# A change to a kernel

A Trainium2 kernel in raw Bass. Each change is traced through the code before it is run; then its result is given, and at the end why.

## The inputs

From the reference program:

~~~python
D_MODEL = 2048
BATCH = 1
SEQ = 256
DEPTH = 2
HEAD_DIM = 128
ATTN_HEADS = 12
ATTN_WIDTH = ATTN_HEADS * HEAD_DIM
DILATION_PATTERNS = ((128, 1), (512, 4), (2048, 16))
ATTN_BLOCK = 128
CONV_WIDTH = 1536
CONV_KERNEL = 3
RET_HEADS = 12
RET_HEAD_DIM = 128
RET_WIDTH = RET_HEADS * RET_HEAD_DIM
RET_CHUNK = 128
ROPE_BASE = 10000.0
NORM_EPS = 1e-6
IN_WIDTHS = (ATTN_WIDTH, ATTN_WIDTH, ATTN_WIDTH, ATTN_WIDTH,
             CONV_WIDTH, CONV_WIDTH, CONV_WIDTH, CONV_WIDTH,
             RET_WIDTH, RET_WIDTH, RET_WIDTH, RET_WIDTH,
             D_MODEL, D_MODEL, D_MODEL)
N_IN = sum(IN_WIDTHS)
kernel_name = "hybrid_dilated_conv_retention_gated_merge"
_drawn_inputs = setup_inputs
def setup_inputs(seed: int = 0) -> dict:
    key = jax.random.key(seed)
    ks = jax.random.split(key, 11)
    f32 = jnp.float32
    x = jax.random.normal(ks[0], (BATCH, SEQ, D_MODEL), f32)
    pre_norm_g = 1.0 + 0.1 * jax.random.normal(ks[1], (DEPTH, D_MODEL), f32)
    post_norm_g = 1.0 + 0.1 * jax.random.normal(ks[2], (DEPTH, D_MODEL), f32)
    w_in = jax.random.normal(ks[3], (DEPTH, D_MODEL, N_IN), f32) * (D_MODEL ** -0.5)
    conv_w = jax.random.normal(ks[4], (DEPTH, CONV_KERNEL, CONV_WIDTH), f32) * (CONV_KERNEL ** -0.5)
    conv_b = 0.02 * jax.random.normal(ks[5], (DEPTH, CONV_WIDTH), f32)
    w_branch_a = jax.random.normal(ks[6], (DEPTH, ATTN_WIDTH, D_MODEL), f32) * (ATTN_WIDTH ** -0.5)
    w_branch_c = jax.random.normal(ks[7], (DEPTH, CONV_WIDTH, D_MODEL), f32) * (CONV_WIDTH ** -0.5)
    w_branch_r = jax.random.normal(ks[8], (DEPTH, RET_WIDTH, D_MODEL), f32) * (RET_WIDTH ** -0.5)
    w_out = jax.random.normal(ks[9], (DEPTH, D_MODEL, D_MODEL), f32) * (D_MODEL ** -0.5)
    return {"x": x, "pre_norm_g": pre_norm_g, "post_norm_g": post_norm_g, "w_in": w_in,
            "conv_w": conv_w, "conv_b": conv_b, "w_branch_a": w_branch_a,
            "w_branch_c": w_branch_c, "w_branch_r": w_branch_r, "w_out": w_out}
def setup_inputs(seed=0):
    import zlib
    import numpy as np
    out = dict(_drawn_inputs(seed))
    spreads = {}
    factors = {'conv_b': 3.398}
    for name, (base, spread) in spreads.items():
        noise = np.random.default_rng([zlib.crc32(name.encode()), seed]).standard_normal(out[name].shape)
        drawn = base * np.exp(spread * noise) if base else spread * noise
        out[name] = __import__('jax').numpy.asarray(drawn.astype(out[name].dtype))
    for name, factor in factors.items():
        out[name] = (out[name] * factor).astype(out[name].dtype)
    return out
~~~

## The kernel

This version passes the check below. Parts that the changes do not touch are left out, as marked.

~~~python
import math
from contextlib import ExitStack
import numpy as np
import concourse.bass as bass
from concourse import mybir
F32 = mybir.dt.float32
F32R = mybir.dt.float32r
ALU = mybir.AluOpType
ACT = mybir.ActivationFunctionType
AX_X = mybir.AxisListType.X
P = 128
DEPTH = 2
D_MODEL = 2048
SEQ = 256
TILES = SEQ // P
WIDTH = 1536
HEADS = WIDTH // P
DILATIONS = ((128, 1), (512, 4), (2048, 16))
ROPE_BASE = 10000.0
EPS = 1e-6
COLS = 512
HPB = COLS // P
GROUPS = WIDTH // COLS
OUT_BLOCKS = D_MODEL // COLS
KT = D_MODEL // P
KT_MIX = WIDTH // P
CHUNK = 4
HALF = 2
RAW_SLOTS = 4
SPLIT_SLOTS = 4
SIDE_BANKS = 4
MIXERS = ("attention", "conv", "retention")
SECTION = {"attention": {"q": 0, "k": 1, "v": 2, "z": 3},
           "conv": {"u": 4, "b": 5, "c": 6, "z": 7},
           "retention": {"q": 8, "k": 9, "v": 10, "z": 11}}
ROLES = {"attention": "vqkz", "conv": "ucbz", "retention": "vqkz"}
GATES_AT = 12 * GROUPS
STEPS = {"attention": HPB + HPB // 2,
         "conv": 0,
         "retention": HPB + HPB // 2}
X_STEPS = TILES * KT // HPB
MERGE_TURNED = 2
MERGE_STEPS = TILES * (OUT_BLOCKS - MERGE_TURNED)
CONST_PARTS = (("ident", P), ("log_count", 3 * P), ("causal", 3 * P), ("cos", TILES * 64),
               ("sin", TILES * 64), ("neg_sin", TILES * 64), ("gamma_q", TILES * HEADS),
               ("gamma_v", TILES * HEADS))
CONST_AT, CONST_COLS = {}, 0
# ... lines 48 to 50 left out
PARAM_COLS = KT + 4 * KT_MIX
# ... lines 52 to 65 left out
BLOCKS = layer_blocks()
NBLOCKS = len(BLOCKS)
FIRST_HALF = [0]
for _b in BLOCKS:
    FIRST_HALF.append(FIRST_HALF[-1] + _b[2] // HALF)
HALVES = FIRST_HALF[-1]
CHUNKS = HALVES * HALF // CHUNK
BLOCK_OF = [n for n, _b in enumerate(BLOCKS) for _ in range(_b[2] // HALF)]
PAIRED = 2
PAIR_CHUNKS = PAIRED * KT // CHUNK
CROSSED = PAIRED * CHUNK // HALF
FINE = 3
def chunk_of(l, h):
    if l == 0 and h < CROSSED:
        return h % PAIRED, h // PAIRED
    return divmod(h, CHUNK // HALF)
def place(l, h):
    n = BLOCK_OF[h]
    if l > 0 or h >= PAIR_CHUNKS * CHUNK // HALF:
        return n, HALF * (h - FIRST_HALF[n])
    i, part = chunk_of(l, h)
    return i % PAIRED, CHUNK * (i // PAIRED) + HALF * part
CHUNK_LIST = [(n, c) for n, _b in enumerate(BLOCKS) for c in range(_b[2] // CHUNK)]
PAIRED_LIST = [(i % PAIRED, i // PAIRED) for i in range(PAIR_CHUNKS)] + CHUNK_LIST[PAIR_CHUNKS:]
PER_BLOCK_GROUP = len(ROLES["attention"])
MIXER_BLOCKS = PER_BLOCK_GROUP * GROUPS + 2 * OUT_BLOCKS
AHEAD = SPLIT_SLOTS
def split_before(j):
    return [0] if j == 0 else [2 * j - 1, 2 * j]
X_HALVES = 2 * OUT_BLOCKS - 1
EARLY = SPLIT_SLOTS
LAST = NBLOCKS - 1
X_ORDER = ((0, 0), (0, 1), (1, 0), (1, 1), (0, 2), (1, 2), (0, 3), (1, 3))
XT_PARTS = ((0, 1), (1, 2)) + tuple((k, k + HALF) for k in range(HALF, KT, HALF))
XT_BEHIND = {2: 1, 3: 2}
PIECES = 3
WARM = 4
FILL = 3
def first_block(mixer, g):
    return MIXER_BLOCKS * MIXERS.index(mixer) + PER_BLOCK_GROUP * g
def step0(mixer, g):
    before = X_STEPS
    for m in MIXERS[:MIXERS.index(mixer)]:
        before += GROUPS * STEPS[m]
    return before + g * STEPS[mixer]
MERGE_STEP0 = step0("retention", GROUPS)
SIDE_STEPS = MERGE_STEP0 + MERGE_STEPS
assert NBLOCKS % 2 == 0 and SIDE_STEPS % SIDE_BANKS == 0
assert HALVES % SPLIT_SLOTS == 0 and CHUNKS % RAW_SLOTS == 0
B = KT // HALF
SQ = 32
QUADS = P // SQ
TURNS = ((0, 3), (3, 6), (6, 9), (9, 12), (12, 14), (14, 16))
def due(table, offset=0):
    out = {}
    for mixer, whats in table.items():
        for g in range(GROUPS):
            for what, at in whats:
                out.setdefault(FIRST_HALF[first_block(mixer, g)] + at + offset, []).append((what, mixer, g))
    return out
def pieces(what, at):
    return [(what + str(i), at + i) for i in range(len(TURNS))]
PE_DUE = due({
# ... lines 129 to 131 left out
ACT_DUE = due({
# ... lines 133 to 135 left out
DVE_DUE = due({
# ... lines 137 to 142 left out
EVICT_DUE = {FIRST_HALF[n + 1] - 1 + AHEAD: n for n in range(NBLOCKS - 1)}
VALUES_LATE = 4
for _n in [first_block("attention", g) for g in range(1, GROUPS)] + [first_block("conv", 0)]:
    EVICT_DUE[FIRST_HALF[_n + 1] - 1 + AHEAD + VALUES_LATE] = EVICT_DUE.pop(FIRST_HALF[_n + 1] - 1 + AHEAD)
SQUARES_FROM = B + 3
X_AFTER = {5: (0, 1), 6: (2, 3)}
EVICT_DUE[SQUARES_FROM + OUT_BLOCKS + 2] = EVICT_DUE.pop(FIRST_HALF[1] - 1 + AHEAD)
MERGE_BLOCK0 = first_block("retention", GROUPS) + OUT_BLOCKS
MERGE_AT = [FIRST_HALF[MERGE_BLOCK0 + j + 1] for j in range(OUT_BLOCKS)]
MERGE_DUE = {MERGE_AT[j] + 2: j for j in range(MERGE_TURNED, OUT_BLOCKS)}
MERGE_DRAIN_DUE = {h + AHEAD: j for h, j in MERGE_DUE.items()}
MERGE_TURN_DUE = {MERGE_AT[j] + i + AHEAD: (j, i) for j in range(MERGE_TURNED) for i in range(len(TURNS))}
MERGE_LEAD_DUE = {MERGE_AT[j] + len(TURNS) + AHEAD: j for j in range(MERGE_TURNED)}
MERGE_TRAIL_DUE = {h + 1: j for h, j in MERGE_LEAD_DUE.items()}
RESIDUAL_DUE = FIRST_HALF[MERGE_BLOCK0 + OUT_BLOCKS] + AHEAD + 1
def build(nc, x, xT, w_in, w_attention, w_conv, w_retention, w_out, post_g, params, consts, out):
# ... lines 159 to 167 left out
    with ExitStack() as ctx:
        def sb(name, shape, dt=F32):
            return ctx.enter_context(nc.sbuf_tensor(name, shape, dt))
        def sem(name):
            return ctx.enter_context(nc.semaphore(name))
# ... lines 173 to 175 left out
        hT_lead = sb("hT_lead", [P, KT, SEQ], F32R)
        hT_trail = sb("hT_trail", [P, KT, SEQ], F32R)
# ... lines 178 to 185 left out
        z_sb = sb("z_sb", [P, TILES, COLS])
        qT = sb("qT", [P, HPB, SEQ])
        kT = sb("kT", [P, HPB, SEQ])
        prodT = sb("prodT", [P, HPB, 2 + SEQ])
        probs = sb("probs", [P, HPB, 3 * P])
        probsT = sb("probsT", [P, HPB, 3 * P])
# ... lines 192 to 195 left out
        ps = [ctx.enter_context(nc.psum_tensor(f"ps{i}", [P, COLS], F32)) for i in range(8)]
        def const(name):
            a, b = CONST_AT[name]
            return cst[:, a:b]
        ident = const("ident")
# ... lines 201 to 204 left out
        def pre_gain(l, k):
            return par_all[:, l * PARAM_COLS + k:l * PARAM_COLS + k + 1]
        def tap(l, i, ch):
            at = l * PARAM_COLS + KT + i * KT_MIX + ch
            return par_all[:, at:at + 1]
        def conv_bias(l, ch):
            return tap(l, 3, ch)
# ... lines 212 to 224 left out
        side_ready = sem("side_ready")
        drained = [sem(f"drained{i}") for i in range(SIDE_BANKS)]
# ... lines 227 to 266 left out
        out_lead = sem("out_lead")
        merged_ready = sem("merged_ready")
        merged_turned = sem("merged_turned")
        merged_trail = sem("merged_trail")
# ... lines 271 to 277 left out
        def chunk_landed(l, i):
            return raw_in[i % RAW_SLOTS], l * (16 * CHUNKS // RAW_SLOTS) + 16 * (i // RAW_SLOTS + 1)
        def done_half(l, h):
            return half_done, l * HALVES + (SPLIT_SLOTS + h + 1)
        def done_block(l, n):
            if l == 0 and n < PAIRED:
                return done_half(l, max(h for h in range(FIRST_HALF[PAIRED]) if place(l, h)[0] == n))
            return done_half(l, FIRST_HALF[n + 1] - 1)
        def moved_out(l, n):
            return evicted[n % 2], l * (TILES * NBLOCKS // 2) + TILES * (n // 2 + 2)
        def bank_free(l, n):
            return evicted[n % 2], l * (TILES * NBLOCKS // 2) + TILES * (n // 2 + 1)
        def step_no(l, m):
            return l * SIDE_STEPS + m - X_STEPS
        def step_ready(l, m):
            return side_ready, step_no(l, m) + 1
        def step_drained(l, m):
            return drained[m % SIDE_BANKS], step_no(l, m) // SIDE_BANKS + 2
        def side_bank_free(l, m):
            return drained[m % SIDE_BANKS], step_no(l, m) // SIDE_BANKS + 1
        def x_no(t, j):
            return X_ORDER.index((t, j))
        def x_added(l, t, j):
            return x_new[j], (l - 1) * TILES + t + 1
        def y_in_place(l, t, j):
            n = LAST - OUT_BLOCKS + 1 + j
            return evicted[n % 2], l * (TILES * NBLOCKS // 2) + TILES * (n // 2 + 1) + t + 1
        def count(semaphore, per_layer):
            return lambda l, n: (semaphore, l * per_layer + n)
# ... lines 307 to 311 left out
        def turned(l, what, mixer, g):
            if what == "probs":
                return probs_turned, len(TURNS) * (l * GROUPS + g + 1)
            if what == "prod":
                return prod_turned, len(TURNS) * (l * GROUPS + g + 1)
            if what == "z":
                return z_turned, len(TURNS) * (l * 3 * GROUPS + group_no[mixer, g] + 1)
            i = GROUPS * (mixer == "retention") + g
            return {"q": q_turned, "k": k_turned}[what], len(TURNS) * (l * 2 * GROUPS + i + 1)
        def merge_step(j, t):
            return MERGE_STEP0 + TILES * (j - MERGE_TURNED) + t
        def lead_no(mixer, g, t):
            return TILES * group_no[mixer, g] + t + 1
        def merge_lead_no(j, t):
            return TILES * 3 * GROUPS + TILES * j + t + 1
        def bank(n, t):
            return ps[2 * (n % 2) + t]
        def side(m):
            return ps[4 + m % SIDE_BANKS]
        def tok(t):
            return slice(t * P, (t + 1) * P)
        def head(h):
            return slice(h * P, (h + 1) * P)
        def out_source(mixer, t):
            return heads4(work2[:, t, :]) if mixer == "conv" else zT(mixer)[:, :, tok(t)]
        def zT(mixer):
            return qT if mixer == "conv" else kT
        def heads4(ap):
            return ap.rearrange("p (h c) -> p h c", h=HPB)
# ... lines 341 to 343 left out
            def xT_load(part):
                a, b = XT_PARTS[part]
                if part in XT_BEHIND:
                    sp.wait_ge(xT_in[XT_BEHIND[part]], 16)
                sp.dma_start(xT_sb[:, a:b, :], xT[:, a:b, :]).then_inc(xT_in[part], 16)
            def raw_load(l, name, tiles, col, c, a, b, i, done):
                sp.dma_start(
                    raw[:, i % RAW_SLOTS, a * COLS:b * COLS].rearrange("p (k n) -> p k n", k=b - a),
                    weights[name][:, l * tiles + c * CHUNK + a:l * tiles + c * CHUNK + b, col:col + COLS],
                ).then_inc(done, 16)
# ... lines 354 to 394 left out
            def wait(semaphore, value):
                pool.wait_ge(semaphore, value)
                pool.sem_inc(pool_passed, 1)
            def rstd(src, mean_sem, mean_value, dst, width, n):
                pool.tensor_scalar(dst, src, 1.0 / width, EPS, ALU.mult, ALU.add).then_inc(mean_sem, 1)
                pool.wait_ge(mean_sem, mean_value)
                return pool.tensor_tensor(dst, dst, exponent[:, 0:n], ALU.pow)
# ... lines 402 to 425 left out
        def _(pe):
            def transposes(l, m, sources):
                pe.wait_ge(*side_bank_free(l, m))
                for i, s in enumerate(sources):
                    last = pe.transpose(side(m)[:, head(i)], s, ident)
                last.then_inc(side_ready, 1)
            def side_steps(l, what, mixer, g):
                m = step0(mixer, g)
                n0 = first_block(mixer, g)
                if what == "scores":
                    pe.wait_ge(*turned(l, "q", mixer, g))
                    pe.wait_ge(*turned(l, "k", mixer, g))
                    for h in range(HPB):
                        s = m + h
                        pe.wait_ge(*side_bank_free(l, s))
                        if mixer == "attention":
                            pe.matmul(side(s)[:, 0:P], qT[:, h, 0:P], kT[:, h, 0:P], start=True, stop=True)
                            pe.matmul(side(s)[:, P:3 * P], qT[:, h, P:SEQ], kT[:, h, :],
                                      start=True, stop=True).then_inc(side_ready, 1)
                        else:
                            pe.matmul(side(s)[:, 0:SEQ], kT[:, h, 0:P], qT[:, h, :], start=True, stop=True)
                            pe.matmul(side(s)[:, SEQ:3 * P], kT[:, h, P:SEQ], qT[:, h, P:SEQ],
                                      start=True, stop=True).then_inc(side_ready, 1)
                elif what == "values":
                    pe.wait_ge(*moved_out(l, n0))
                    s0 = m + STEPS[mixer] - HPB // 2
                    if mixer == "attention":
                        pe.wait_ge(*turned(l, "probs", mixer, g))
                    else:
                        for i in range(HPB):
                            pe.wait_ge(*step_drained(l, s0 - HPB + i))
                    for i in range(HPB // 2):
                        pe.wait_ge(*side_bank_free(l, s0 + i))
                        for hh in range(2):
                            h = 2 * i + hh
                            o = side(s0 + i)[:, 2 * hh * P:(2 * hh + 2) * P]
                            pe.matmul(o[:, 0:P], probsT[:, h, 0:P], v_sb[:, 0, head(h)], start=True, stop=True)
                            pe.matmul(o[:, P:2 * P], probsT[:, h, P:2 * P], v_sb[:, 0, head(h)],
                                      start=True, stop=False)
                            last = pe.matmul(o[:, P:2 * P], probsT[:, h, 2 * P:3 * P], v_sb[:, 1, head(h)],
                                             start=False, stop=True)
                        last.then_inc(side_ready, 1)
            def wait_stationary(l, n, k, tiles):
                kind, mixer, _role, j = BLOCKS[n][3]
                if n == 0 and l == 0:
# ... lines 471 to 477 left out
                elif kind == "out" and j == 0 and k % HPB == 0 and k // HPB < MERGE_TURNED:
                    pe.wait_ge(merged_trail, TILES * (MERGE_TURNED * l + k // HPB + 1))
                elif kind == "out" and j == 0 and k % HPB == 0:
                    for t in range(TILES):
                        pe.wait_ge(*step_drained(l, merge_step(k // HPB, t)))
            def multiply(l, h, tiles=(0, 1)):
                n, k0 = place(l, h)
                kind = BLOCKS[n][3][0]
                lead, trail = (oT_lead, oT_trail) if kind == "branch" else (hT_lead, hT_trail)
                slot = h % SPLIT_SLOTS
                wait_stationary(l, n, k0, tiles)
                if k0 == 0 and tiles[0] == 0:
                    pe.wait_ge(*bank_free(l, n))
                if l == 0 and h < FINE:
                    pe.wait_ge(first_trail, h + 1)
                else:
                    pe.wait_ge(trail_ready, l * HALVES + (2 * RAW_SLOTS + h + 1))
                for i in range(HALF):
                    if l == 0 and (n == 0 or h < FINE) and i > 0:
                        if n == 0:
                            wait_stationary(l, n, k0 + i, tiles)
                        pe.wait_ge(trail_ready, 2 * RAW_SLOTS + h + 1)
                    k = k0 + i
                    wl = w_lead[:, slot, i * COLS:(i + 1) * COLS]
                    wt = w_trail[:, slot, i * COLS:(i + 1) * COLS]
                    for t in tiles:
                        acc = bank(n, t)[:, :]
                        pe.matmul(acc, lead[:, k, tok(t)], wl, start=(k == 0), stop=False)
                        pe.matmul(acc, lead[:, k, tok(t)], wt, start=False, stop=False)
                        last = pe.matmul(acc, trail[:, k, tok(t)], wl, start=False,
                                         stop=(k == BLOCKS[n][2] - 1))
                if tiles[-1] == TILES - 1:
                    last.then_inc(half_done, 1)
                elif h == HALVES - 1:
                    last.then_inc(early_done, 1)
            def x_step(l, t, j):
                pe.wait_ge(*x_added(l, t, j))
                transposes(l, x_no(t, j), [gates[:, t, head(HPB * j + i)] for i in range(HPB)])
            def warm(times):
                for _ in range(times):
                    pe.matmul(side(SIDE_BANKS - 1)[:, 0:SEQ], kT[:, 0, 0:P], kT[:, 0, :], start=True, stop=True)
            pe.wait_ge(cleared, 1)
            warm(WARM)
            for l in range(DEPTH):
                for h in range(HALVES - EARLY):
                    if l > 0 and h < EARLY:
                        continue
                    multiply(l, h)
                    if l == 0 and h == 0:
                        warm(FILL)
                    for what, mixer, g in PE_DUE.get(h, []):
                        side_steps(l, what, mixer, g)
                    if h in MERGE_DUE:
# ... lines 531 to 533 left out
                        for t in range(TILES):
                            transposes(l, merge_step(j, t),
                                       [merged[:, t, head(HPB * j + i)] for i in range(HPB)])
                for h in range(HALVES - EARLY, HALVES):
                    multiply(l, h, (0,))
                if l + 1 == DEPTH:
                    for h in range(HALVES - EARLY, HALVES):
# ... lines 541 to 547 left out
                multiply(l, HALVES - 1, (1,))
                multiply(l + 1, 0, (0,))
                multiply(l + 1, 1, (0,))
                multiply(l + 1, 2, (0,))
                x_step(l + 1, 1, 0)
                multiply(l + 1, 3, (0,))
                x_step(l + 1, 1, 1)
                for h, (t, j) in enumerate(X_ORDER[EARLY:]):
# ... lines 556 to 558 left out
        def _(act):
# ... lines 560 to 607 left out
            def square_y(l, n, t):
                j = BLOCKS[n][3][3]
                act.activation(z_sb[:, t, :], bank(n, t)[:, :], ACT.Square, scale=D_MODEL ** -0.5,
                               accum_out=y_ssq[t][:, j:j + 1]).then_inc(y_squared, 1)
            def lead_of_step(l, s, dst):
                act.wait_ge(*step_ready(l, s))
                act.activation(dst, heads4(side(s)[:, :]), ACT.Copy).then_inc(out_lead, 1)
            def side_work(l, what, mixer, g):
                m = step0(mixer, g)
                if what == "exp":
                    act.wait_ge(neg_max_ready, l * GROUPS + (g + 1))
                    for h in range(HPB):
                        for t, cols in ((0, slice(0, P)), (1, slice(P, 3 * P))):
                            c = TILES * h + t
                            last = act.activation(probs[:, h, cols], probs[:, h, cols], ACT.Exp,
                                                  bias=neg_max[:, c:c + 1], accum_out=row_sum[:, c:c + 1])
                        last.then_inc(exp_ready, 1)
                elif what == "square":
                    s0 = m + STEPS[mixer] - HPB // 2
                    for i in range(HPB // 2):
                        act.wait_ge(*step_drained(l, s0 + i))
                    act.activation(q_sb[:, :, :].rearrange("p a c -> p (a c)"),
                                   ret_o.rearrange("p h t e -> p (h t e)"), ACT.Square).then_inc(o_squared, 1)
                elif what == "out":
                    if mixer != "conv":
                        act.wait_ge(*turned(l, "z", mixer, g))
                    for t in range(TILES):
                        dst = oT_lead[:, HPB * g:HPB * (g + 1), tok(t)]
                        if mixer == "conv":
                            act.wait_ge(conv_product, l * (TILES * GROUPS) + TILES * g + t + 1)
                        act.activation(dst, out_source(mixer, t), ACT.Copy).then_inc(out_lead, 1)
            def x_lead_of(l, t, j):
                m = x_no(t, j)
                act.wait_ge(*step_ready(l, m))
                for i in range(HPB):
                    k = HPB * j + i
                    last = act.activation(hT_lead[:, k, tok(t)], side(m)[:, head(i)], ACT.Copy,
                                          scale=pre_gain(l, k))
                last.then_inc(x_lead, 1)
            def xT_lead_of(k):
                for part, (a, _b) in enumerate(XT_PARTS):
                    if k == a:
                        act.wait_ge(xT_in[part], 16)
                act.activation(hT_lead[:, k, :], xT_sb[:, k, :], ACT.Copy,
                               scale=pre_gain(0, k)).then_inc(xT_lead, 1)
# ... lines 653 to 656 left out
            for l in range(DEPTH):
# ... lines 658 to 683 left out
                for h in range(X_HALVES if l else 1, HALVES + AHEAD):
# ... lines 685 to 712 left out
                    if h in MERGE_LEAD_DUE:
                        j = MERGE_LEAD_DUE[h]
                        act.wait_ge(merged_turned, len(TURNS) * (MERGE_TURNED * l + j + 1))
                        for t in range(TILES):
                            act.activation(hT_lead[:, HPB * j:HPB * (j + 1), tok(t)], (kT, qT)[j][:, :, tok(t)],
                                           ACT.Copy).then_inc(out_lead, 1)
                    if h in MERGE_DRAIN_DUE:
                        j = MERGE_DRAIN_DUE[h]
# ... lines 721 to 731 left out
        def _(dve):
            def split_trail(l, h):
                i, part = chunk_of(l, h)
                part = part * HALF * COLS
                s = h % SPLIT_SLOTS
                if l == 0 and h < FINE:
                    for k in range(HALF):
                        cols = slice(k * COLS, (k + 1) * COLS)
                        if k < HALF - 1:
                            dve.wait_ge(first_lead, h + 1)
                        else:
                            dve.wait_ge(lead_ready, h + 1)
                        dve.tensor_tensor(w_trail[:, s, cols], raw[:, i, part + k * COLS:part + (k + 1) * COLS],
                                          w_lead[:, s, cols].bitcast(F32),
                                          ALU.subtract).then_inc(trail_ready if k == HALF - 1 else first_trail, 1)
                    return
                dve.wait_ge(lead_ready, l * HALVES + (h + 1))
                dve.tensor_tensor(w_trail[:, s, :], raw[:, i % RAW_SLOTS, part:part + HALF * COLS],
                                  w_lead[:, s, :].bitcast(F32), ALU.subtract).then_inc(trail_ready, 1)
# ... lines 751 to 815 left out
            def gain_y(l, n, t):
                j = BLOCKS[n][3][3]
                cols = slice(COLS * j, COLS * (j + 1))
                dve.tensor_tensor(merged[:, t, cols], bank(n, t)[:, :], post_gain[:, cols],
                                  ALU.mult).then_inc(evicted[n % 2], 1)
            def mean_y(l, t):
                dve.wait_ge(y_squared, l * (TILES * OUT_BLOCKS) + TILES * (OUT_BLOCKS - 1) + t + 1)
                dve.tensor_reduce(y_sum[:, t:t + 1], y_ssq[t], AX_X, ALU.add).then_inc(y_sum_ready, 1)
            def trail_of_step(l, s, lead_count, lead, dst):
                dve.wait_ge(*lead_steps(l, lead_count))
                dve.tensor_tensor(dst, heads4(side(s)[:, :]), lead.bitcast(F32),
                                  ALU.subtract).then_inc(drained[s % SIDE_BANKS], 1)
            def side_work(l, what, mixer, g):
                m = step0(mixer, g)
                n0 = first_block(mixer, g)
                if what[:-1] in ("q", "k", "prod", "probs", "z"):
                    turn(l, what[:-1], mixer, g, int(what[-1]))
                elif what == "scores":
                    for h in range(HPB):
                        s = m + h
                        dve.wait_ge(*step_ready(l, s))
                        if mixer == "attention":
                            dve.scalar_tensor_tensor(probs[:, h, :], side(s)[:, 0:3 * P], P ** -0.5,
                                                     const("log_count"), ALU.mult, ALU.add).then_inc(drained[s % SIDE_BANKS], 1)
                        else:
                            dve.tensor_tensor(probsT[:, h, :], side(s)[:, 0:3 * P], const("causal"),
                                              ALU.mult).then_inc(drained[s % SIDE_BANKS], 1)
                    if mixer == "attention":
                        for h in range(HPB):
                            dve.wait_ge(*step_drained(l, m + h))
                        by_tile = neg_max.rearrange("p (h t) -> p h t", t=TILES)
                        dve.tensor_reduce(by_tile[:, :, 0], probs[:, :, 0:P], AX_X, ALU.max, negate=True)
                        dve.tensor_reduce(by_tile[:, :, 1], probs[:, :, P:3 * P], AX_X, ALU.max,
                                          negate=True).then_inc(neg_max_ready, 1)
                elif what == "sums":
                    dve.wait_ge(exp_ready, l * (HPB * GROUPS) + HPB * (g + 1))
                    dve.reciprocal(row_inv, row_sum).then_inc(inv_ready, 1)
                elif what == "values" and mixer == "attention":
# ... lines 854 to 856 left out
                    for i in range(HPB // 2):
                        dve.wait_ge(*step_ready(l, s0 + i))
                        for hh in range(2):
                            for t in range(TILES):
                                h = 2 * i + hh
                                last = dve.scalar_tensor_tensor(
                                    z_sb[:, t, head(h)], side(s0 + i)[:, head(2 * hh + t)],
                                    row_inv[:, TILES * h + t:TILES * h + t + 1], z_sb[:, t, head(h)],
                                    ALU.mult, ALU.mult)
                        last.then_inc(drained[(s0 + i) % SIDE_BANKS], 1)
                elif what == "values":
                    s0 = m + STEPS[mixer] - HPB // 2
                    for i in range(HPB // 2):
                        h = HPB * g + 2 * i
                        gq = gamma_q[:, h:h + 2, :].unsqueeze(3).to_broadcast((P, 2, TILES, P))
                        dve.wait_ge(*step_ready(l, s0 + i))
                        dve.tensor_tensor(ret_o[:, 2 * i:2 * i + 2, :, :],
                                          side(s0 + i)[:, :].rearrange("p (h t e) -> p h t e", h=2, t=TILES), gq,
                                          ALU.mult).then_inc(drained[(s0 + i) % SIDE_BANKS], 1)
                elif what == "norm":
                    dve.wait_ge(o_squared, l * GROUPS + (g + 1))
                    dve.tensor_reduce(o_ssq, q_sb[:, :, :].rearrange("p a (b e) -> p (a b) e", e=P), AX_X,
                                      ALU.add).then_inc(o_ssq_ready, 1)
                elif what == "gate" and mixer == "retention":
                    dve.wait_ge(o_rstd_ready, l * GROUPS + (g + 1))
# ... lines 882 to 923 left out
            def square_of(ap, row, col, inner):
                rows = ap[SQ * row:SQ * (row + 1)].rearrange("p a (b x) -> p a b x", b=inner)
                return rows[:, :, :, SQ * col:SQ * (col + 1)]
            def turn(l, what, mixer, g, piece):
# ... lines 928 to 953 left out
                for n in range(a, b):
# ... lines 955 to 961 left out
                    last = dve.transpose(turned_to[:, :, :, SQ * i:SQ * (i + 1)], rows[:, :, :, SQ * j:SQ * (j + 1)])
                last.then_inc(done, 1)
            def x_trail_of(l, t, j):
                m = x_no(t, j)
                dve.wait_ge(x_lead, (l - 1) * X_STEPS + (m + 1))
                for i in range(HPB):
                    k = HPB * j + i
                    last = dve.scalar_tensor_tensor(hT_trail[:, k, tok(t)], side(m)[:, head(i)],
                                                    pre_gain(l, k), hT_lead[:, k, tok(t)].bitcast(F32),
                                                    ALU.mult, ALU.subtract)
                last.then_inc(drained[m % SIDE_BANKS], 1)
            dve.sem_inc(trail_ready, 2 * RAW_SLOTS)
            dve.sem_inc(half_done, SPLIT_SLOTS)
            for e in evicted:
                dve.sem_inc(e, TILES)
            for d in drained:
                dve.sem_inc(d, 1)
            dve.memset(kT[:, 0, :], 0.0).then_inc(cleared, 1)
            dve.wait_ge(zeroed, 2 + TILES)
            dve.wait_ge(params_in, 16)
            def xT_trail_of(k):
                dve.wait_ge(xT_lead, k + 1)
                dve.scalar_tensor_tensor(hT_trail[:, k, :], xT_sb[:, k, :], pre_gain(0, k),
                                         hT_lead[:, k, :].bitcast(F32), ALU.mult, ALU.subtract).then_inc(xT_trail, 1)
            def add_y(l, t, j):
                cols = slice(COLS * j, COLS * (j + 1))
                dve.wait_ge(y_rstd_ready, TILES * l + t + 1)
                dve.wait_ge(residual_in[j], 16 * (l + 2))
                dve.wait_ge(*y_in_place(l, t, j))
                dve.scalar_tensor_tensor(gates[:, t, cols], merged[:, t, cols], y_rstd[:, t:t + 1],
                                         gates[:, t, cols], ALU.mult, ALU.add).then_inc(x_new[j], 1)
            for l in range(DEPTH):
# ... lines 994 to 1000 left out
                else:
# ... lines 1002 to 1005 left out
                    split_trail(l, 0)
                    x_trail_of(l, 0, 0)
                    split_trail(l, 1)
                    mean_y(l - 1, 1)
                    x_trail_of(l, 0, 1)
                    split_trail(l, 2)
                    add_y(l - 1, 1, 0)
                    split_trail(l, 3)
# ... lines 1014 to 1028 left out
                for h in range(X_HALVES if l else 1, HALVES + AHEAD):
# ... lines 1030 to 1042 left out
                    if h in MERGE_TURN_DUE:
                        j, piece = MERGE_TURN_DUE[h]
                        if piece == 0:
                            dve.wait_ge(*merged_tiles(l, TILES * (OUT_BLOCKS + j + 1)))
                            dve.wait_ge(out_trail, TILES * GROUPS * len(MIXERS) * (l + 1))
                        a, b = TURNS[piece]
                        for n in range(a, b):
                            last = dve.transpose(
                                square_of((kT, qT)[j], n % QUADS, n // QUADS, TILES),
                                square_of(merged[:, :, COLS * j:COLS * (j + 1)], n // QUADS, n % QUADS, HPB)
                                .rearrange("p t h x -> p h t x"))
                        last.then_inc(merged_turned, 1)
                    if h in MERGE_TRAIL_DUE:
                        j = MERGE_TRAIL_DUE[h]
                        for t in range(TILES):
                            lead = hT_lead[:, HPB * j:HPB * (j + 1), tok(t)]
                            dve.wait_ge(*lead_steps(l, merge_lead_no(j, t)))
                            dve.tensor_tensor(hT_trail[:, HPB * j:HPB * (j + 1), tok(t)], (kT, qT)[j][:, :, tok(t)],
                                              lead.bitcast(F32), ALU.subtract).then_inc(merged_trail, 1)
                    if h in MERGE_DRAIN_DUE:
                        j = MERGE_DRAIN_DUE[h]
                        for t in range(TILES):
                            trail_of_step(l, merge_step(j, t), merge_lead_no(j, t),
                                          hT_lead[:, HPB * j:HPB * (j + 1), tok(t)],
                                          hT_trail[:, HPB * j:HPB * (j + 1), tok(t)])
            for t in range(TILES):
                mean_y(DEPTH - 1, t)
                gain_y(DEPTH - 1, LAST, t)
                for j in range(OUT_BLOCKS):
# ... lines 1072 to 1077 left out
    log_count = np.where(held > 0, np.log(np.maximum(held, 1.0)), -1e30)
    causal = (tk >= tq).astype(np.float64)
# ... lines 1080 to 1095 left out
def kernel(x, pre_norm_g, post_norm_g, w_in, conv_w, conv_b, w_branch_a, w_branch_c, w_branch_r, w_out):
    import concourse.bacc as bacc
    from concourse.bass_utils import run_bass_kernel_spmd
    def by_channel(a):
        a = np.asarray(a)
        return a.reshape(DEPTH, -1, P).transpose(2, 0, 1)
# ... lines 1102 to 1112 left out
    aps = [nc.dram_tensor(k, v.shape, mybir.dt.from_np(v.dtype), kind="ExternalInput").ap()
           for k, v in arrays.items()]
    out = nc.dram_tensor("out", (SEQ, D_MODEL), F32, kind="ExternalOutput").ap()
# ... lines 1116 to 1119 left out
~~~

## The check

Each version is built for the chip and then run in the instruction-level simulator with its race detector on. The run must end, and the outputs must be finite and agree with the reference within bounds. A version can fail by a data race, a semaphore race, a deadlock, NaN or inf, wrong values, a read of memory that it has not written, or a refusal by the build. The simulator fills memory that was never written with NaN and refuses most reads of bytes that still belong to an earlier tile.

## Change 1, to the kernel above

~~~diff
--- before.py
+++ after.py
@@ -39,7 +39,7 @@
          "conv": 0,
          "retention": HPB + HPB // 2}
 X_STEPS = TILES * KT // HPB
-MERGE_TURNED = 2
+MERGE_TURNED = 3
 MERGE_STEPS = TILES * (OUT_BLOCKS - MERGE_TURNED)
 CONST_PARTS = (("ident", P), ("log_count", 3 * P), ("causal", 3 * P), ("cos", TILES * 64),
                ("sin", TILES * 64), ("neg_sin", TILES * 64), ("gamma_q", TILES * HEADS),
@@ -100,7 +100,6 @@
 XT_BEHIND = {2: 1, 3: 2}
 PIECES = 3
 WARM = 4
-FILL = 3
 def first_block(mixer, g):
     return MIXER_BLOCKS * MIXERS.index(mixer) + PER_BLOCK_GROUP * g
 def step0(mixer, g):
@@ -110,7 +109,7 @@
     return before + g * STEPS[mixer]
 MERGE_STEP0 = step0("retention", GROUPS)
 SIDE_STEPS = MERGE_STEP0 + MERGE_STEPS
-assert NBLOCKS % 2 == 0 and SIDE_STEPS % SIDE_BANKS == 0
+assert NBLOCKS % 2 == 0
 assert HALVES % SPLIT_SLOTS == 0 and CHUNKS % RAW_SLOTS == 0
 B = KT // HALF
 SQ = 32
@@ -289,12 +288,14 @@
             return evicted[n % 2], l * (TILES * NBLOCKS // 2) + TILES * (n // 2 + 1)
         def step_no(l, m):
             return l * SIDE_STEPS + m - X_STEPS
+        def bank_no(l, m):
+            return step_no(l, m) % SIDE_BANKS
         def step_ready(l, m):
             return side_ready, step_no(l, m) + 1
         def step_drained(l, m):
-            return drained[m % SIDE_BANKS], step_no(l, m) // SIDE_BANKS + 2
+            return drained[bank_no(l, m)], step_no(l, m) // SIDE_BANKS + 2
         def side_bank_free(l, m):
-            return drained[m % SIDE_BANKS], step_no(l, m) // SIDE_BANKS + 1
+            return drained[bank_no(l, m)], step_no(l, m) // SIDE_BANKS + 1
         def x_no(t, j):
             return X_ORDER.index((t, j))
         def x_added(l, t, j):
@@ -326,8 +327,8 @@
             return TILES * 3 * GROUPS + TILES * j + t + 1
         def bank(n, t):
             return ps[2 * (n % 2) + t]
-        def side(m):
-            return ps[4 + m % SIDE_BANKS]
+        def side(l, m):
+            return ps[4 + bank_no(l, m)]
         def tok(t):
             return slice(t * P, (t + 1) * P)
         def head(h):
@@ -427,7 +428,7 @@
             def transposes(l, m, sources):
                 pe.wait_ge(*side_bank_free(l, m))
                 for i, s in enumerate(sources):
-                    last = pe.transpose(side(m)[:, head(i)], s, ident)
+                    last = pe.transpose(side(l, m)[:, head(i)], s, ident)
                 last.then_inc(side_ready, 1)
             def side_steps(l, what, mixer, g):
                 m = step0(mixer, g)
@@ -439,12 +440,12 @@
                         s = m + h
                         pe.wait_ge(*side_bank_free(l, s))
                         if mixer == "attention":
-                            pe.matmul(side(s)[:, 0:P], qT[:, h, 0:P], kT[:, h, 0:P], start=True, stop=True)
-                            pe.matmul(side(s)[:, P:3 * P], qT[:, h, P:SEQ], kT[:, h, :],
+                            pe.matmul(side(l, s)[:, 0:P], qT[:, h, 0:P], kT[:, h, 0:P], start=True, stop=True)
+                            pe.matmul(side(l, s)[:, P:3 * P], qT[:, h, P:SEQ], kT[:, h, :],
                                       start=True, stop=True).then_inc(side_ready, 1)
                         else:
-                            pe.matmul(side(s)[:, 0:SEQ], kT[:, h, 0:P], qT[:, h, :], start=True, stop=True)
-                            pe.matmul(side(s)[:, SEQ:3 * P], kT[:, h, P:SEQ], qT[:, h, P:SEQ],
+                            pe.matmul(side(l, s)[:, 0:SEQ], kT[:, h, 0:P], qT[:, h, :], start=True, stop=True)
+                            pe.matmul(side(l, s)[:, SEQ:3 * P], kT[:, h, P:SEQ], qT[:, h, P:SEQ],
                                       start=True, stop=True).then_inc(side_ready, 1)
                 elif what == "values":
                     pe.wait_ge(*moved_out(l, n0))
@@ -458,7 +459,7 @@
                         pe.wait_ge(*side_bank_free(l, s0 + i))
                         for hh in range(2):
                             h = 2 * i + hh
-                            o = side(s0 + i)[:, 2 * hh * P:(2 * hh + 2) * P]
+                            o = side(l, s0 + i)[:, 2 * hh * P:(2 * hh + 2) * P]
                             pe.matmul(o[:, 0:P], probsT[:, h, 0:P], v_sb[:, 0, head(h)], start=True, stop=True)
                             pe.matmul(o[:, P:2 * P], probsT[:, h, P:2 * P], v_sb[:, 0, head(h)],
                                       start=True, stop=False)
@@ -480,7 +481,7 @@
                 elif kind == "out" and j == 0 and k % HPB == 0:
                     for t in range(TILES):
                         pe.wait_ge(*step_drained(l, merge_step(k // HPB, t)))
-            def multiply(l, h, tiles=(0, 1)):
+            def multiply(l, h, tiles=(0, 1), amid=None):
                 n, k0 = place(l, h)
                 kind = BLOCKS[n][3][0]
                 lead, trail = (oT_lead, oT_trail) if kind == "branch" else (hT_lead, hT_trail)
@@ -506,6 +507,8 @@
                         pe.matmul(acc, lead[:, k, tok(t)], wt, start=False, stop=False)
                         last = pe.matmul(acc, trail[:, k, tok(t)], wl, start=False,
                                          stop=(k == BLOCKS[n][2] - 1))
+                    if amid is not None and i == 0:
+                        x_step(*amid)
                 if tiles[-1] == TILES - 1:
                     last.then_inc(half_done, 1)
                 elif h == HALVES - 1:
@@ -513,18 +516,14 @@
             def x_step(l, t, j):
                 pe.wait_ge(*x_added(l, t, j))
                 transposes(l, x_no(t, j), [gates[:, t, head(HPB * j + i)] for i in range(HPB)])
-            def warm(times):
-                for _ in range(times):
-                    pe.matmul(side(SIDE_BANKS - 1)[:, 0:SEQ], kT[:, 0, 0:P], kT[:, 0, :], start=True, stop=True)
             pe.wait_ge(cleared, 1)
-            warm(WARM)
+            for _ in range(WARM):
+                pe.matmul(ps[4 + SIDE_BANKS - 1][:, 0:SEQ], kT[:, 0, 0:P], kT[:, 0, :], start=True, stop=True)
             for l in range(DEPTH):
                 for h in range(HALVES - EARLY):
                     if l > 0 and h < EARLY:
                         continue
                     multiply(l, h)
-                    if l == 0 and h == 0:
-                        warm(FILL)
                     for what, mixer, g in PE_DUE.get(h, []):
                         side_steps(l, what, mixer, g)
                     if h in MERGE_DUE:
@@ -548,8 +547,7 @@
                 multiply(l, HALVES - 1, (1,))
                 multiply(l + 1, 0, (0,))
                 multiply(l + 1, 1, (0,))
-                multiply(l + 1, 2, (0,))
-                x_step(l + 1, 1, 0)
+                multiply(l + 1, 2, (0,), amid=(l + 1, 1, 0))
                 multiply(l + 1, 3, (0,))
                 x_step(l + 1, 1, 1)
                 for h, (t, j) in enumerate(X_ORDER[EARLY:]):
@@ -611,7 +609,7 @@
                                accum_out=y_ssq[t][:, j:j + 1]).then_inc(y_squared, 1)
             def lead_of_step(l, s, dst):
                 act.wait_ge(*step_ready(l, s))
-                act.activation(dst, heads4(side(s)[:, :]), ACT.Copy).then_inc(out_lead, 1)
+                act.activation(dst, heads4(side(l, s)[:, :]), ACT.Copy).then_inc(out_lead, 1)
             def side_work(l, what, mixer, g):
                 m = step0(mixer, g)
                 if what == "exp":
@@ -641,7 +639,7 @@
                 act.wait_ge(*step_ready(l, m))
                 for i in range(HPB):
                     k = HPB * j + i
-                    last = act.activation(hT_lead[:, k, tok(t)], side(m)[:, head(i)], ACT.Copy,
+                    last = act.activation(hT_lead[:, k, tok(t)], side(l, m)[:, head(i)], ACT.Copy,
                                           scale=pre_gain(l, k))
                 last.then_inc(x_lead, 1)
             def xT_lead_of(k):
@@ -714,7 +712,7 @@
                         j = MERGE_LEAD_DUE[h]
                         act.wait_ge(merged_turned, len(TURNS) * (MERGE_TURNED * l + j + 1))
                         for t in range(TILES):
-                            act.activation(hT_lead[:, HPB * j:HPB * (j + 1), tok(t)], (kT, qT)[j][:, :, tok(t)],
+                            act.activation(hT_lead[:, HPB * j:HPB * (j + 1), tok(t)], (kT, qT)[j % 2][:, :, tok(t)],
                                            ACT.Copy).then_inc(out_lead, 1)
                     if h in MERGE_DRAIN_DUE:
                         j = MERGE_DRAIN_DUE[h]
@@ -823,8 +821,8 @@
                 dve.tensor_reduce(y_sum[:, t:t + 1], y_ssq[t], AX_X, ALU.add).then_inc(y_sum_ready, 1)
             def trail_of_step(l, s, lead_count, lead, dst):
                 dve.wait_ge(*lead_steps(l, lead_count))
-                dve.tensor_tensor(dst, heads4(side(s)[:, :]), lead.bitcast(F32),
-                                  ALU.subtract).then_inc(drained[s % SIDE_BANKS], 1)
+                dve.tensor_tensor(dst, heads4(side(l, s)[:, :]), lead.bitcast(F32),
+                                  ALU.subtract).then_inc(drained[bank_no(l, s)], 1)
             def side_work(l, what, mixer, g):
                 m = step0(mixer, g)
                 n0 = first_block(mixer, g)
@@ -835,11 +833,11 @@
                         s = m + h
                         dve.wait_ge(*step_ready(l, s))
                         if mixer == "attention":
-                            dve.scalar_tensor_tensor(probs[:, h, :], side(s)[:, 0:3 * P], P ** -0.5,
-                                                     const("log_count"), ALU.mult, ALU.add).then_inc(drained[s % SIDE_BANKS], 1)
+                            dve.scalar_tensor_tensor(probs[:, h, :], side(l, s)[:, 0:3 * P], P ** -0.5,
+                                                     const("log_count"), ALU.mult, ALU.add).then_inc(drained[bank_no(l, s)], 1)
                         else:
-                            dve.tensor_tensor(probsT[:, h, :], side(s)[:, 0:3 * P], const("causal"),
-                                              ALU.mult).then_inc(drained[s % SIDE_BANKS], 1)
+                            dve.tensor_tensor(probsT[:, h, :], side(l, s)[:, 0:3 * P], const("causal"),
+                                              ALU.mult).then_inc(drained[bank_no(l, s)], 1)
                     if mixer == "attention":
                         for h in range(HPB):
                             dve.wait_ge(*step_drained(l, m + h))
@@ -860,10 +858,10 @@
                             for t in range(TILES):
                                 h = 2 * i + hh
                                 last = dve.scalar_tensor_tensor(
-                                    z_sb[:, t, head(h)], side(s0 + i)[:, head(2 * hh + t)],
+                                    z_sb[:, t, head(h)], side(l, s0 + i)[:, head(2 * hh + t)],
                                     row_inv[:, TILES * h + t:TILES * h + t + 1], z_sb[:, t, head(h)],
                                     ALU.mult, ALU.mult)
-                        last.then_inc(drained[(s0 + i) % SIDE_BANKS], 1)
+                        last.then_inc(drained[bank_no(l, (s0 + i))], 1)
                 elif what == "values":
                     s0 = m + STEPS[mixer] - HPB // 2
                     for i in range(HPB // 2):
@@ -871,8 +869,8 @@
                         gq = gamma_q[:, h:h + 2, :].unsqueeze(3).to_broadcast((P, 2, TILES, P))
                         dve.wait_ge(*step_ready(l, s0 + i))
                         dve.tensor_tensor(ret_o[:, 2 * i:2 * i + 2, :, :],
-                                          side(s0 + i)[:, :].rearrange("p (h t e) -> p h t e", h=2, t=TILES), gq,
-                                          ALU.mult).then_inc(drained[(s0 + i) % SIDE_BANKS], 1)
+                                          side(l, s0 + i)[:, :].rearrange("p (h t e) -> p h t e", h=2, t=TILES), gq,
+                                          ALU.mult).then_inc(drained[bank_no(l, (s0 + i))], 1)
                 elif what == "norm":
                     dve.wait_ge(o_squared, l * GROUPS + (g + 1))
                     dve.tensor_reduce(o_ssq, q_sb[:, :, :].rearrange("p a (b e) -> p (a b) e", e=P), AX_X,
@@ -966,10 +964,10 @@
                 dve.wait_ge(x_lead, (l - 1) * X_STEPS + (m + 1))
                 for i in range(HPB):
                     k = HPB * j + i
-                    last = dve.scalar_tensor_tensor(hT_trail[:, k, tok(t)], side(m)[:, head(i)],
+                    last = dve.scalar_tensor_tensor(hT_trail[:, k, tok(t)], side(l, m)[:, head(i)],
                                                     pre_gain(l, k), hT_lead[:, k, tok(t)].bitcast(F32),
                                                     ALU.mult, ALU.subtract)
-                last.then_inc(drained[m % SIDE_BANKS], 1)
+                last.then_inc(drained[bank_no(l, m)], 1)
             dve.sem_inc(trail_ready, 2 * RAW_SLOTS)
             dve.sem_inc(half_done, SPLIT_SLOTS)
             for e in evicted:
@@ -1006,8 +1004,8 @@
                     split_trail(l, 0)
                     x_trail_of(l, 0, 0)
                     split_trail(l, 1)
+                    x_trail_of(l, 0, 1)
                     mean_y(l - 1, 1)
-                    x_trail_of(l, 0, 1)
                     split_trail(l, 2)
                     add_y(l - 1, 1, 0)
                     split_trail(l, 3)
@@ -1045,10 +1043,12 @@
                         if piece == 0:
                             dve.wait_ge(*merged_tiles(l, TILES * (OUT_BLOCKS + j + 1)))
                             dve.wait_ge(out_trail, TILES * GROUPS * len(MIXERS) * (l + 1))
+                            if j > 1:
+                                dve.wait_ge(merged_trail, TILES * (MERGE_TURNED * l + j - 1))
                         a, b = TURNS[piece]
                         for n in range(a, b):
                             last = dve.transpose(
-                                square_of((kT, qT)[j], n % QUADS, n // QUADS, TILES),
+                                square_of((kT, qT)[j % 2], n % QUADS, n // QUADS, TILES),
                                 square_of(merged[:, :, COLS * j:COLS * (j + 1)], n // QUADS, n % QUADS, HPB)
                                 .rearrange("p t h x -> p h t x"))
                         last.then_inc(merged_turned, 1)
@@ -1057,7 +1057,7 @@
                         for t in range(TILES):
                             lead = hT_lead[:, HPB * j:HPB * (j + 1), tok(t)]
                             dve.wait_ge(*lead_steps(l, merge_lead_no(j, t)))
-                            dve.tensor_tensor(hT_trail[:, HPB * j:HPB * (j + 1), tok(t)], (kT, qT)[j][:, :, tok(t)],
+                            dve.tensor_tensor(hT_trail[:, HPB * j:HPB * (j + 1), tok(t)], (kT, qT)[j % 2][:, :, tok(t)],
                                               lead.bitcast(F32), ALU.subtract).then_inc(merged_trail, 1)
                     if h in MERGE_DRAIN_DUE:
                         j = MERGE_DRAIN_DUE[h]
~~~

### Trace

1. Hunks, in the diff's order.
 - `MERGE_TURNED` 2 to 3: step counts, three DUE tables, `merged_turned`/`merged_trail` targets.
 - `FILL` and its call removed; `warm` inlined on `ps[7]`.
 - Assertion on `SIDE_STEPS % SIDE_BANKS` dropped.
 - `bank_no(l, m)` added; `step_drained`, `side_bank_free`, `side` and every `drained[...]` increment use it (`ps[4..7]`).
 - `multiply` gains `amid`; `x_step(l+1, 1, 0)` moves inside `multiply(l+1, 2, (0,))`.
 - Lead, trail and turn pick `(kT, qT)[j % 2]`; a turn with `j > 1` first waits on `merged_trail`.
 - DVE: `x_trail_of(l, 0, 1)` moves before `mean_y(l - 1, 1)`.

2. Step numbering. `X_STEPS` = 2·16/4 = 8; attention and retention give 3·6 each, so `MERGE_STEP0` = 44. `MERGE_STEPS` = 2·(4−3) = 2 and `SIDE_STEPS` = 46. Layer 0 uses m = 8..45, steps 0..37. Layer 1 uses m = 0..45, steps 38..83. The numbering is gapless, though 46 is not a multiple of 4.

3. Does the bank scheme hold without the assertion? Step s uses bank s % 4 and is that bank's use number s // 4. `drained` starts at 1, so the drain of s brings it to s // 4 + 2, the `step_drained` value, and the wait before reuse is s // 4 + 1. Step 0: bank 0, free at 1, drained at 2. Step 36 (m = 44): bank 0, free at 10, drained at 11. Step 38 (layer 1, m = 0): bank 2, free at 10, which is the drain of step 34. Step 40 (m = 2): bank 0, free at 11. Step 83: bank 3, free at 21. Had m % 4 remained in one printed place, the layers would disagree, but all printed increments go through `bank_no`: scores, both values forms, `trail_of_step`, `x_trail_of`. PE, ACT and DVE all call `side(l, ...)`. The numbering closes.

4. PE order against `side_ready`. Merge steps 36, 37 come at the single `MERGE_DUE` entry, j = 3. The calls for (0,0) and (0,1) are in lines left out; (1,0), (1,1) are m = 2, 3 and then `X_ORDER[EARLY:]` gives m = 4..7. Moving (1,0) earlier within `multiply(l+1, 2)` keeps it ahead of (1,1), so the counts still name the intended steps.

5. Warm. `ps[4 + SIDE_BANKS - 1]` is the same `ps[7]`; its `kT[:, 0, :]` was zeroed before `cleared`. The removed FILL carried no wait or increment. Step 3 later overwrites `ps[7]` with `start=True` on the same engine; the Trainium skill's TensorE page states that matmuls complete in program order.

6. Halves around the merge. `MERGE_BLOCK0` = 40 + 12 + 4 = 56, and `NBLOCKS` is taken as 64. `layer_blocks` is left out; if blocks 56..59 are the branch products of `KT_MIX` = 12 tiles, each has 6 halves, consistent with hT being overwritten from this point on. With `HALVES` = 488, block 60 starts at 456 and `MERGE_AT` = 438, 444, 450, 456. Turn keys are 442..447, 448..453, 454..459, with no collision. Leads fall at 448, 454, 460; trails at 449, 455, 461; the j = 3 transposes at 458, drained at 462.

7. Can the j = 2 turn overwrite `kT` while j = 0 is still read? At 454 DVE waits for `merged_trail` ≥ 2·(3l + 1): 2 in layer 0, 8 in layer 1. Each layer adds 6, so these are the second trail of j = 0. Those trails read `kT` on DVE and follow `lead_steps`, which ACT's copies out of `kT` increment. Both readers have finished. The producing trails precede the wait at 449, so DVE does not wait on its own future.

8. Do the j = 2 readers see complete data? ACT waits `merged_turned` ≥ 6·(3l + 3), that is 18 then 36: all six pieces. DVE's trail then waits lead 18 + 4 + t + 1. `out_lead` order stays j = 0, 1, 2, then the drained j = 3, totalling 26 per layer independently of `MERGE_TURNED`. `merged` columns 1024..1535 are ready by `merged_tiles(l, 14)`. `gain_y` overwrites them only after out block 62, later on the DVE queue, and the turn's completion is already known through `merged_turned`.

9. Does the later j = 2 path lock PE? Block 60 reaches k = 8 at half 460 and waits `merged_trail` ≥ 2·(3l + 3), produced in DVE iteration 461. That iteration's split uses slot 461 % 4 = 1, last used by half 457. ACT's iteration 460 needs half 456 and the turn through iteration 459. Neither needs half 460, so no cycle appears. For k = 12 at half 462, PE waits `step_drained(l, 44 + t)`, with transposes issued after half 458 and drained in iteration 462, needing slot half 458.

10. hT hazard. j = 2 writes k = 8..11 at 460, after the gate reads that j = 0 at 448 already had to follow, and before out reads of those k. Nothing overlaps.

11. `amid`: could `x_step(l+1, 1, 0)` between k = 4 and k = 5 block or disturb accumulation? It writes step 40's bank, `ps[4]`; the open group is in `bank(0, 0)` = `ps[0]`. The Trainium skill's PSUM page limits the `first_mm` clearing to the written bank, so the group survives. Its wait needs `add_y(l, 1, 0)`, which on DVE follows `split_trail(l+1, 2)`, the trail already awaited by this multiply. `mean_y` for tile 1 rests on `multiply(l, HALVES - 1, (1,))`, issued earlier on PE. No printed DVE predecessor waits for the rest of half 2. `x_step` is defined before `multiply` is first called.

12. The DVE swap. `x_trail_of(l, 0, 1)` needs `x_lead` for m = 1, whose transpose uses tile 0, normalised by tile 0's statistics. `mean_y(l-1, 1)` yields tile 1's sum, first needed by `add_y(l-1, 1, 0)` after `split_trail(l, 2)`. The two touch different buffers. ACT's order there is left out; the printed lines show no reason for ACT's m = 1 copy to need that mean.

13. Weighing. Numbering, banks and counts agree in both layers, and each new wait has an earlier producer. The riskiest new access is the j = 2 turn into `kT`, closed by `dve.wait_ge(merged_trail, TILES * (MERGE_TURNED * l + j - 1))`. The residual doubt lies in left-out lines; the forecast is a pass.

Verdict before the run: it passes the check (chance of passing: 89 in 100).

### Result

The version passed the check. It also gave the right result on a Trainium2 chip.

## Why change 1 passed

A near version failed with a semaphore race:

~~~text
SemaphoreRace: Activation (I-16358) waits for semaphore $109 side_ready >= 37, which can be met by PE (I-7878) (incremented it to 37) and also by PE (I-7884) (incremented it to 40): on hardware the wait may pass after either.
~~~

From that version to this one (the hunks that bear on the fault; 11 others are left out):

~~~diff
--- before.py
+++ after.py
@@ -109,7 +109,6 @@
     return before + g * STEPS[mixer]
 MERGE_STEP0 = step0("retention", GROUPS)
-UNUSED_STEPS = -(MERGE_STEP0 + MERGE_STEPS) % SIDE_BANKS
-SIDE_STEPS = MERGE_STEP0 + MERGE_STEPS + UNUSED_STEPS
-assert NBLOCKS % 2 == 0 and SIDE_STEPS % SIDE_BANKS == 0
+SIDE_STEPS = MERGE_STEP0 + MERGE_STEPS
+assert NBLOCKS % 2 == 0
 assert HALVES % SPLIT_SLOTS == 0 and CHUNKS % RAW_SLOTS == 0
 B = KT // HALF
@@ -290,10 +289,12 @@
         def step_no(l, m):
             return l * SIDE_STEPS + m - X_STEPS
+        def bank_no(l, m):
+            return step_no(l, m) % SIDE_BANKS
         def step_ready(l, m):
             return side_ready, step_no(l, m) + 1
         def step_drained(l, m):
-            return drained[m % SIDE_BANKS], step_no(l, m) // SIDE_BANKS + 2
+            return drained[bank_no(l, m)], step_no(l, m) // SIDE_BANKS + 2
         def side_bank_free(l, m):
-            return drained[m % SIDE_BANKS], step_no(l, m) // SIDE_BANKS + 1
+            return drained[bank_no(l, m)], step_no(l, m) // SIDE_BANKS + 1
         def x_no(t, j):
             return X_ORDER.index((t, j))
@@ -327,6 +328,6 @@
         def bank(n, t):
             return ps[2 * (n % 2) + t]
-        def side(m):
-            return ps[4 + m % SIDE_BANKS]
+        def side(l, m):
+            return ps[4 + bank_no(l, m)]
         def tok(t):
             return slice(t * P, (t + 1) * P)
@@ -533,6 +534,4 @@
                             transposes(l, merge_step(j, t),
                                        [merged[:, t, head(HPB * j + i)] for i in range(HPB)])
-                        if j == OUT_BLOCKS - 1:
-                            pe.sem_inc(side_ready, UNUSED_STEPS)
                 for h in range(HALVES - EARLY, HALVES):
                     multiply(l, h, (0,))
@@ -1067,7 +1066,4 @@
                                           hT_lead[:, HPB * j:HPB * (j + 1), tok(t)],
                                           hT_trail[:, HPB * j:HPB * (j + 1), tok(t)])
-                        if j == OUT_BLOCKS - 1:
-                            for m in range(SIDE_STEPS - UNUSED_STEPS, SIDE_STEPS):
-                                dve.sem_inc(drained[m % SIDE_BANKS], 1)
             for t in range(TILES):
                 mean_y(DEPTH - 1, t)
~~~

With `MERGE_TURNED = 3`, 44 + 2 = 46 side steps is not a multiple of 4. It could most easily break in `step_no` and the bank mapping: `m % SIDE_BANKS` would misplace layer 1. `return step_no(l, m) % SIDE_BANKS` keeps it right: step 37 ends layer 0, 38 opens layer 1, and step 38's bank 2 waits for 10, the value from draining step 34. `side_ready` needs no filler; every printed increment after warm-up rides on a transpose or matmul.

The near version instead padded 46 to 48 and issued `pe.sem_inc(side_ready, UNUSED_STEPS)` after the merge transposes. Step 36 (m = 44, layer 0) waits for 37: I-7878, reaching 37, is the last transpose of t = 0; layer 0's 38 steps add one each, so I-7884, reaching 40, is that bare `sem_inc`, 38 + 2. The message says the wait "may pass after either". The deciding rule is the Trainium skill's PSUM page: a sequencer instruction waits for earlier ones to be dispatched, not completed, so its increment is no completion signal. Early, 36 + 2 = 38 would admit ACT before the bank is written; that chip effect was not run. The passing version deletes the filler in `side_ready` and in `drained`.

Reusing `kT` for j = 2 is closed by `dve.wait_ge(merged_trail, TILES * (MERGE_TURNED * l + j - 1))`.

The trace in hindsight. The forecast was right. Steps 2 and 3 decided it: gapless numbering, with banks taken from the running step; 37, 38, 83 and the bank values recount correctly. Step 7 closed the `kT` reuse.

False: step 1, "three DUE tables": five depend on `MERGE_TURNED` (`MERGE_DUE`, `MERGE_DRAIN_DUE`, `MERGE_TURN_DUE`, `MERGE_LEAD_DUE`, `MERGE_TRAIL_DUE`). Step 3, "all printed increments go through `bank_no`": the seeding loop `for d in drained: dve.sem_inc(d, 1)` does not.

Steps 6 and 10 rested on the left-out `layer_blocks`, steps 7 and 8 on `lead_steps`, step 8 also on `merged_tiles`, step 9 on the left-out split loops, steps 4 and 12 on unseen calls and ACT order. The passing run settles those doubts for the simulator, and the chip run gave a right result.

To carry over. When a step count stops dividing evenly by its banks, check that bank, wait value and increment all follow one gapless running number. If a bare `sem_inc` fills the gap instead, check whether it can meet a wait meant for an engine instruction's completion.
